# Moving the low-part split of one weight unit in four from VectorE to ScalarE plus an accumulating GpSimd DMA, with new handshakes around the weight ring

A Trainium2 kernel in raw Bass, reviewed for correctness before it was run.

## The reference

~~~python
import math
import jax
import jax.numpy as jnp
from jax import lax
import numpy as np
D_MODEL = 2048
BATCH = 1
SEQ = 256
DEPTH = 1
RET_QK_DIM = 128
RET_V_DIM = 256
RET_HEADS = D_MODEL // RET_V_DIM
RET_QK_WIDTH = RET_HEADS * RET_QK_DIM
RET_WIDTH = RET_HEADS * RET_V_DIM
CHUNK = 128
DIFF_HEAD_DIM = 128
DIFF_V_DIM = 2 * DIFF_HEAD_DIM
DIFF_HEADS = D_MODEL // DIFF_V_DIM
DIFF_QK_WIDTH = DIFF_HEADS * 2 * DIFF_HEAD_DIM
DIFF_WIDTH = DIFF_HEADS * DIFF_V_DIM
Q_BLOCK = 128
ROPE_THETA = 10000.0
NORM_EPS = 1e-6
SUBLN_EPS = 1e-5
SPLIT_SIZES = (RET_QK_WIDTH, RET_QK_WIDTH, RET_WIDTH, RET_WIDTH,
               DIFF_QK_WIDTH, DIFF_QK_WIDTH, DIFF_WIDTH, DIFF_WIDTH,
               D_MODEL, D_MODEL)
SPLIT_POINTS = tuple(int(v) for v in np.cumsum(SPLIT_SIZES)[:-1])
IN_WIDTH = int(sum(SPLIT_SIZES))
kernel_name = 'hybrid_retention_diffattn_gated_block'
def rmsnorm(x, w, eps):
    xf = x.astype(jnp.float32)
    y = xf * lax.rsqrt(jnp.mean(xf * xf, axis=-1, keepdims=True) + eps)
    if w is not None:
        y = y * w.astype(jnp.float32)
    return y.astype(x.dtype)
def rotary_tables(pos, inv_freq, dtype):
    ang = pos[:, None] * inv_freq[None, :]
    emb = jnp.concatenate([ang, ang], axis=-1)
    return jnp.cos(emb).astype(dtype)[:, None, :], jnp.sin(emb).astype(dtype)[:, None, :]
def rotate_half(x):
    x1, x2 = jnp.split(x, 2, axis=-1)
    return jnp.concatenate([-x2, x1], axis=-1)
def apply_rotary(x, cos, sin):
    return x * cos + rotate_half(x) * sin
def retention(q, k, v):
    b, s, h, dk = q.shape
    dv = v.shape[-1]
    n = s // CHUNK
    log_gamma = jnp.log1p(-jnp.exp2(-5.0 - jnp.arange(h, dtype=jnp.float32)))
    qc = q.reshape(b, n, CHUNK, h, dk)
    kc = k.reshape(b, n, CHUNK, h, dk)
    vc = v.reshape(b, n, CHUNK, h, dv)
    idx = jnp.arange(CHUNK, dtype=jnp.float32)
    rel = idx[:, None] - idx[None, :]
    decay_mask = jnp.where(rel >= 0.0,
                           jnp.exp(log_gamma[:, None, None] * jnp.maximum(rel, 0.0)[None]),
                           0.0)
    scores = jnp.einsum('bnqhd,bnkhd->bnhqk', qc, kc) * decay_mask
    o_intra = jnp.einsum('bnhqk,bnkhe->bnqhe', scores, vc)
    zeta = jnp.exp(log_gamma[None, :] * (CHUNK - 1.0 - idx)[:, None])
    kv = jnp.einsum('bnkhd,bnkhe->bnhde', kc, vc * zeta[:, :, None])
    chunk_decay = jnp.exp(log_gamma * CHUNK)[:, None, None]
    def step(state, kv_i):
        return state * chunk_decay + kv_i, state
    init = jnp.zeros((b, h, dk, dv), kv.dtype)
    _, prev = lax.scan(step, init, jnp.moveaxis(kv, 1, 0))
    prev = jnp.moveaxis(prev, 0, 1)
    xi = jnp.exp(log_gamma[None, :] * (idx + 1.0)[:, None])
    o_cross = jnp.einsum('bnqhd,bnhde->bnqhe', qc, prev) * xi[:, :, None]
    return (o_intra + o_cross).reshape(b, s, h, dv)
def diff_attention(q, k, v, lam):
    b, s, h, _, d = q.shape
    n = s // Q_BLOCK
    qb = (q * (d ** -0.5)).reshape(b, n, Q_BLOCK, h, 2, d)
    qb = jnp.moveaxis(qb, 1, 0)
    key_pos = jnp.arange(s)
    def block(args):
        q_blk, i = args
        q_pos = i * Q_BLOCK + jnp.arange(Q_BLOCK)
        scores = jnp.einsum('bqhcd,bkhcd->bhcqk', q_blk, k).astype(jnp.float32)
        causal = key_pos[None, :] <= q_pos[:, None]
        scores = jnp.where(causal, scores, -jnp.inf)
        probs = jax.nn.softmax(scores, axis=-1)
        attn = probs[:, :, 0] - lam * probs[:, :, 1]
        return jnp.einsum('bhqk,bkhe->bqhe', attn.astype(v.dtype), v)
    out = lax.map(block, (qb, jnp.arange(n)))
    return jnp.moveaxis(out, 0, 1).reshape(b, s, h, 2 * d)
def setup_inputs(seed: int = 0) -> dict:
    key = jax.random.key(seed)
    ks = jax.random.split(key, 12)
    f32 = jnp.float32
    x = jax.random.normal(ks[0], (BATCH, SEQ, D_MODEL), f32)
    norm_w = 1.0 + 0.02 * jax.random.normal(ks[1], (DEPTH, D_MODEL), f32)
    w_in = jax.random.normal(ks[2], (DEPTH, D_MODEL, IN_WIDTH), f32) * D_MODEL ** -0.5
    w_ret_up = jax.random.normal(ks[3], (DEPTH, RET_WIDTH, D_MODEL), f32) * RET_WIDTH ** -0.5
    w_diff_up = jax.random.normal(ks[4], (DEPTH, DIFF_WIDTH, D_MODEL), f32) * DIFF_WIDTH ** -0.5
    w_out = jax.random.normal(ks[5], (DEPTH, D_MODEL, D_MODEL), f32) * D_MODEL ** -0.5
    lambda_q1 = 0.1 * jax.random.normal(ks[6], (DEPTH, DIFF_HEAD_DIM), f32)
    lambda_k1 = 0.1 * jax.random.normal(ks[7], (DEPTH, DIFF_HEAD_DIM), f32)
    lambda_q2 = 0.1 * jax.random.normal(ks[8], (DEPTH, DIFF_HEAD_DIM), f32)
    lambda_k2 = 0.1 * jax.random.normal(ks[9], (DEPTH, DIFF_HEAD_DIM), f32)
    subln_w = 1.0 + 0.02 * jax.random.normal(ks[10], (DEPTH, DIFF_V_DIM), f32)
    final_norm_w = 1.0 + 0.02 * jax.random.normal(ks[11], (D_MODEL,), f32)
    return {'x': x, 'norm_w': norm_w, 'w_in': w_in, 'w_ret_up': w_ret_up,
            'w_diff_up': w_diff_up, 'w_out': w_out, 'lambda_q1': lambda_q1,
            'lambda_k1': lambda_k1, 'lambda_q2': lambda_q2, 'lambda_k2': lambda_k2,
            'subln_w': subln_w, 'final_norm_w': final_norm_w}
def reference(x, norm_w, w_in, w_ret_up, w_diff_up, w_out, lambda_q1, lambda_k1,
              lambda_q2, lambda_k2, subln_w, final_norm_w):
    b, s, _ = x.shape
    pos = jnp.arange(s, dtype=jnp.float32)
    ret_inv_freq = jnp.exp(-math.log(10000.0) * jnp.linspace(0.0, 1.0, RET_QK_DIM // 2, dtype=jnp.float32))
    rope_inv_freq = ROPE_THETA ** (-jnp.arange(0, DIFF_HEAD_DIM, 2, dtype=jnp.float32) / DIFF_HEAD_DIM)
    ret_cos, ret_sin = rotary_tables(pos, ret_inv_freq, x.dtype)
    rope_cos, rope_sin = rotary_tables(pos, rope_inv_freq, x.dtype)
    h = x
    for l in range(DEPTH):
        xn = rmsnorm(h, norm_w[l], NORM_EPS)
        proj = xn @ w_in[l]
        (rq, rk, rv, rz, dq, dk, dv, dz, g_ret, g_diff) = jnp.split(proj, SPLIT_POINTS, axis=-1)
        rq = apply_rotary(rq.reshape(b, s, RET_HEADS, RET_QK_DIM), ret_cos, ret_sin)
        rk = apply_rotary(rk.reshape(b, s, RET_HEADS, RET_QK_DIM) * (RET_QK_DIM ** -0.5), ret_cos, ret_sin)
        rv = rv.reshape(b, s, RET_HEADS, RET_V_DIM)
        o_ret = retention(rq, rk, rv).astype(h.dtype)
        o_ret = rmsnorm(o_ret, None, NORM_EPS).reshape(b, s, RET_WIDTH)
        o_ret = o_ret * jax.nn.silu(rz)
        dq = apply_rotary(dq.reshape(b, s, 2 * DIFF_HEADS, DIFF_HEAD_DIM), rope_cos, rope_sin)
        dk = apply_rotary(dk.reshape(b, s, 2 * DIFF_HEADS, DIFF_HEAD_DIM), rope_cos, rope_sin)
        dq = dq.reshape(b, s, DIFF_HEADS, 2, DIFF_HEAD_DIM)
        dk = dk.reshape(b, s, DIFF_HEADS, 2, DIFF_HEAD_DIM)
        dv = dv.reshape(b, s, DIFF_HEADS, DIFF_V_DIM)
        lam_init = 0.8 - 0.6 * math.exp(-0.3 * l)
        lam = (jnp.exp(jnp.sum(lambda_q1[l].astype(jnp.float32) * lambda_k1[l].astype(jnp.float32)))
               - jnp.exp(jnp.sum(lambda_q2[l].astype(jnp.float32) * lambda_k2[l].astype(jnp.float32)))
               + lam_init)
        o_diff = diff_attention(dq, dk, dv, lam).astype(h.dtype)
        o_diff = rmsnorm(o_diff, subln_w[l], SUBLN_EPS) * (1.0 - lam_init)
        o_diff = o_diff.reshape(b, s, DIFF_WIDTH) * jax.nn.silu(dz)
        mixed = (jax.nn.sigmoid(g_ret) * (o_ret @ w_ret_up[l])
                 + jax.nn.sigmoid(g_diff) * (o_diff @ w_diff_up[l]))
        h = h + mixed @ w_out[l]
    return rmsnorm(h, final_norm_w, NORM_EPS)
_drawn_inputs = setup_inputs
def setup_inputs(seed=0):
    import zlib
    import numpy as np
    out = dict(_drawn_inputs(seed))
    spreads = {}
    factors = {'norm_w': 3.48,
     'lambda_q1': 30.988,
     'lambda_q2': 4.15,
     'lambda_k2': 5.648,
     'subln_w': 22.432,
     'final_norm_w': 8.457,
     'lambda_k1': 2.671}
    for name, (base, spread) in spreads.items():
        noise = np.random.default_rng([zlib.crc32(name.encode()), seed]).standard_normal(out[name].shape)
        drawn = base * np.exp(spread * noise) if base else spread * noise
        out[name] = jnp.asarray(drawn.astype(out[name].dtype))
    for name, factor in factors.items():
        out[name] = (out[name] * factor).astype(out[name].dtype)
    return out
~~~

## The kernel before

This version passed the check below.

Parts that the change does not touch are left out, as marked.

~~~python
from contextlib import ExitStack
import numpy as np
import concourse.bass as bass
from concourse import mybir
P = 128
F32 = mybir.dt.float32
F32R = mybir.dt.float32r
ALU = mybir.AluOpType
ACT = mybir.ActivationFunctionType
AX_X = mybir.AxisListType.X
TOKENS, D = 256, 2048
BLOCKS = TOKENS // P
KT = D // P
COLS = 512
KU = 2
UNITS = KT // KU
RING = 4
AHEAD = 3
GROUPS_D = D // COLS
HALF = COLS // 2
QK = 128
V = 256
HEADS = D // V
QT = COLS // QK
RQ, RK, RV, RZ = 0, 1024, 2048, 4096
DQ, DK, DV, DZ = 6144, 8192, 10240, 12288
G_RET, G_DIFF = 14336, 16384
LAM_INIT = 0.2
NORM_EPS, SUBLN_EPS = 1e-6, 1e-5
MOST_NEGATIVE = -3.4028234663852886e38
RET_ITS, RET_G = 2, 8
UP_ITS, UP_G = 2, 2
DIFF_ITS, DIFF_G = 4, 5
U_RET = 0
U_UP = U_RET + RET_ITS * RET_G * UNITS
U_DIFF = U_UP + UP_ITS * UP_G * UNITS
U_TAIL = U_DIFF + DIFF_ITS * DIFF_G * UNITS
U_OUT = U_TAIL + GROUPS_D * UNITS
U_END = U_OUT + GROUPS_D * UNITS
X_HALVES = 2
X_NORM_STEPS = 3
FIRST = UNITS - AHEAD
HALVED = 4
ROTATE_Q, ROTATE_K = (13, 10), (17, 16)
SQUARE = 32
STRIPS = P // SQUARE
TURN = 16 * STRIPS
WARM_UPS = 8
TURN_LAG = AHEAD + RING + 1
def first_order():
    for g in range(3):
        yield g, 0
    for u in range(1, UNITS // 2):
        for g in range(2):
            yield g, u
    for g in range(2):
        for u in range(UNITS // 2, UNITS):
            yield g, u
    for u in range(1, UNITS):
        yield 2, u
ORDER = tuple(first_order())
X_PAIR_AT = {ORDER.index((0, j)): j for j in range(UNITS)}
def unit_at(n):
    return ORDER[n] if n < len(ORDER) else (n // UNITS, n % UNITS)
def weight_groups():
    for it in range(RET_ITS):
        for first, step in ((RQ, COLS), (RK, COLS), (RZ, 2 * COLS), (RZ + COLS, 2 * COLS), (RV, 2 * COLS),
                            (RV + COLS, 2 * COLS), (G_RET, 2 * COLS), (G_RET + COLS, 2 * COLS)):
            yield "in", it * step + first
    for j in range(GROUPS_D):
        yield "ret_up", j * COLS
    for it in range(DIFF_ITS):
        for first in (DQ, DK, DZ, DV, G_DIFF):
            yield "in", it * COLS + first
    for name in ("diff_up", "out"):
        for j in range(GROUPS_D):
            yield name, j * COLS
def ret_uses(it, j):
    return it * 4 + (1 + j)
def up_uses(it, j):
    return it + (9 + j)
def diff_uses_low(it, j):
    return it * 2 + (11 + j)
def diff_uses_high(it, j):
    return it * 4 + (9 + j)
def ret_turns(it, j):
# ... lines 87 to 97 left out
def build(nc, x, x_t, norm_w, w_in, w_ret_up, w_diff_up, w_out, lambda_q1, lambda_k1, lambda_q2,
# ... lines 99 to 102 left out
    with ExitStack() as ctx:
        def sb(name, shape, dt=F32):
            return ctx.enter_context(nc.sbuf_tensor(name, shape, dt))
        def sem(name):
            return ctx.enter_context(nc.semaphore(name))
        raw = sb("raw", [P, RING, KU, COLS])
        w_hi = sb("w_hi", [P, RING, KU, COLS], F32R)
        w_lo = sb("w_lo", [P, RING, KU, COLS], F32R)
        xt_hi = sb("xt_hi", [P, KT, TOKENS], F32R)
        xt_lo = sb("xt_lo", [P, KT, TOKENS], F32R)
# ... lines 113 to 148 left out
        inv_sum = sb("inv_sum", [P, 2, 4])
        h_ss = sb("h_ss", [P, BLOCKS, GROUPS_D + 1])
        h_most = sb("h_most", [P, BLOCKS])
        h_more = sb("h_more", [P, BLOCKS])
        h_sum = sb("h_sum", [P, BLOCKS])
        h_ms = sb("h_ms", [P, BLOCKS])
        h_rstd = sb("h_rstd", [P, BLOCKS])
        xt_raw = mixed[:, :, :].rearrange("p b n -> p (b n)").rearrange("p (k t) -> p k t", k=KT)
        bank = [ctx.enter_context(nc.psum_tensor(f"bank{b}", [P, COLS], F32)) for b in range(8)]
        xt_landed = [sem(f"xt_landed{j}") for j in range(UNITS)]
        norm_w_landed = sem("norm_w_landed")
        x_landed = sem("x_landed")
        rope_landed = [sem("ret_rope_landed"), sem("diff_rope_landed")]
        decay_landed = sem("decay_landed")
        lambda_landed = sem("lambda_landed")
        tables_landed = sem("tables_landed")
        first_x_landed = sem("first_x_landed")
        half_landed = [sem(f"half_landed{n}") for n in range(HALVED)]
        half_hi_ready = sem("half_hi_ready")
        raw_landed = [sem(f"raw_landed{s}") for s in range(RING)]
        hi_ready = sem("hi_ready")
        units_split = sem("units_split")
        units_done = sem("units_done")
        filled = [sem(f"filled{b}") for b in range(8)]
        drained = [sem(f"drained{b}") for b in range(8)]
        ones_ready = sem("ones_ready")
        pool_consts_ready = sem("pool_consts_ready")
        x_norm_step = sem("x_norm_step")
        rope_ready = sem("rope_ready")
        xt_hi_ready = sem("xt_hi_ready")
        xt_lo_ready = sem("xt_lo_ready")
        x_squared = sem("x_squared")
        lam_step = sem("lam_step")
        sub_ready = sem("sub_ready")
        neg_lam_ready = sem("neg_lam_ready")
        rot_parts = sem("rot_parts")
        rot_ready = sem("rot_ready")
        z_sigmoid = sem("z_sigmoid")
        z_weighted = sem("z_weighted")
        squares_done = sem("squares_done")
        ms_ready = sem("ms_ready")
        rstd_ready = sem("rstd_ready")
        ot_hi_ready = sem("ot_hi_ready")
# ... lines 192 to 244 left out
            return t[:, :, b * P:(b + 1) * P].rearrange("p m (i r) -> p m i r", r=SQUARE)
        def by_heads(strips):
            return strips.rearrange("p (i m r) -> p m i r", m=QT, r=SQUARE)
        def right_strips(b):
            return zs[:, b, COLS:2 * COLS]
        def right_whole(b, m):
            return right_strips(b).rearrange("p (i m r) -> p m i r", m=QT, r=SQUARE)[:, m, :, :]
        def left_strips(b):
            return normed[:, b, :, :, :].rearrange("p e b t -> p (e b t)")
        def load_x_t(eng, j, pairs):
            ks = slice(KU * j, KU * (j + pairs))
            eng.dma_start(xt_raw[:, ks, :], x_t[:, ks, :]).then_inc(xt_landed[j], 16)
        def load_rope(eng, kinds, landed):
            eng.dma_start(rope_sb[:, kinds, :, :], rope[kinds].rearrange("s (b p) c -> p s b c", p=P)) \
               .then_inc(landed, 16)
        block = ctx.enter_context(nc.Block())
        @block.sync
        def _(sp):
            def load_unit(w, n, u, col):
                s = n % RING
                sp.wait_ge(units_split, 2 * (n + 1))
                if n == 0:
                    sp.dma_start(xt_raw[:, 0, :], x_t[:, 0, :]).then_inc(first_x_landed, 16)
                    sp.dma_start(raw[:, s, 0, :], w[:, 0, col:col + COLS]).then_inc(half_landed[0], 16)
                    sp.dma_start(xt_raw[:, 1:KU, :], x_t[:, 1:KU, :]).then_inc(xt_landed[0], 16)
                    sp.dma_start(raw[:, s, 1:KU, :], w[:, 1:KU, col:col + COLS]).then_inc(raw_landed[s], 16)
                elif n < HALVED:
                    k = u * KU
                    sp.dma_start(raw[:, s, 0, :], w[:, k, col:col + COLS]).then_inc(half_landed[n], 16)
                    sp.dma_start(raw[:, s, 1:KU, :], w[:, k + 1:k + KU, col:col + COLS]).then_inc(raw_landed[s], 16)
                else:
                    sp.dma_start(raw[:, s, :, :], w[:, u * KU:(u + 1) * KU, col:col + COLS]) \
                      .then_inc(raw_landed[s], 16)
            def turn(slot, event, dst, size):
                sp.wait_ge(squares_ready[slot], event + 1)
                for i in range(STRIPS):
                    rows = slice(i * SQUARE, (i + 1) * SQUARE)
                    sp.dma_start(dst[:, i, :], squares_t[rows, slot, 0:STRIPS * size].rearrange("c (j e) -> c j e", j=STRIPS)) \
                      .then_inc(turned[slot], 16)
            def turn_right(b, event):
                turn(b, event, right_strips(b).rearrange("p (i e) -> p i e", i=STRIPS), P)
            def turn_left(b, event):
                turn(b, event, left_strips(b).rearrange("p (i e) -> p i e", i=STRIPS), P)
            def turn_head(m, event, head):
                if head >= 2:
                    sp.wait_ge(ot_lo_ready, head - 1)
                turn(m % 2, event, rot[:, m % 2, :].rearrange("p (i e) -> p i e", i=STRIPS), P)
            def turn_attn(a, event):
                turn(a, event, attn_t(a).rearrange("p (i e) -> p i e", i=STRIPS), 3 * SQUARE)
            def turn_mixed(j, b):
                if j:
                    sp.wait_ge(mt_lo_ready, 2 * j)
                turn(b, tail_turns(j), rot[:, b, :].rearrange("p (i e) -> p i e", i=STRIPS), P)
            groups = tuple(weight_groups())
            for turn_of in range(len(groups)):
                for n in range(turn_of * UNITS, (turn_of + 1) * UNITS):
                    g, u = unit_at(n)
                    name, col = groups[g]
                    behind = n - TURN_LAG
                    if U_RET <= behind < U_UP:
                        it, s = (behind - U_RET) // (RET_G * UNITS), (behind - U_RET) % (RET_G * UNITS)
                        if s in (ROTATE_Q[it], ROTATE_Q[it] + 1):
                            turn_right(s - ROTATE_Q[it], ret_turns(it, 0))
                        if s in (ROTATE_K[it], ROTATE_K[it] + 1):
                            turn_left(s - ROTATE_K[it], ret_turns(it, 1))
                        if s in (45, 46, 53, 54):
                            m = {45: 0, 46: 1, 53: 2, 54: 3}[s]
                            turn_head(m, ret_turns(it, 2 + m // 2), it * 4 + m)
                    if U_DIFF <= behind < U_TAIL:
                        it, s = (behind - U_DIFF) // (DIFF_G * UNITS), (behind - U_DIFF) % (DIFF_G * UNITS)
                        if s in (8, 9):
# ... lines 316 to 329 left out
                    if n in (8, 10):
                        load_x_t(sp, n - 4, 2)
                    load_unit(weight[name], n, u, col)
                    if n in (11, 12):
                        b = n - 11
                        sp.dma_start(gate[:, b, :], x[b * P:(b + 1) * P, :]).then_inc(x_landed, 16)
                    if n == 13:
                        load_rope(sp, slice(0, 1), rope_landed[0])
                    if n == 33:
                        load_rope(sp, slice(1, 3), rope_landed[1])
                    if n == 19:
                        sp.wait_ge(x_squared, BLOCKS)
                        sp.dma_start(decay_sb, decay).then_inc(decay_landed, 16)
                    if n == 34:
                        sp.dma_start(sub08[:, :], subln_w.broadcast_to([P, V])).then_inc(tables_landed, 16)
                        sp.dma_start(causal_sb[:], causal).then_inc(tables_landed, 16)
                    if n == 35:
                        for i, row in enumerate((lambda_q1, lambda_k1, lambda_q2, lambda_k2)):
                            sp.dma_start(lam_row(i), row.broadcast_to([P, P])).then_inc(lambda_landed, 16)
            for b in range(BLOCKS):
                for i in range(GROUPS_D // 2):
                    sp.wait_ge(y_even, b * (GROUPS_D // 2) + i + 1)
                    sp.wait_ge(y_odd, b * (GROUPS_D // 2) + i + 1)
                    cols = slice(2 * i * COLS, 2 * (i + 1) * COLS)
                    sp.dma_start(out[b * P:(b + 1) * P, cols], mixed[:, b, cols]).then_inc(stored, 16)
            sp.wait_ge(stored, 16 * BLOCKS * (GROUPS_D // 2))
        @block.gpsimd
        def _(pool):
            pool.memset(ones[:], 1.0).then_inc(ones_ready, 1)
            pool.memset(minus_half[:], -0.5).then_inc(pool_consts_ready, 1)
            pool.memset(eps_sb[:, 0:2], NORM_EPS).then_inc(pool_consts_ready, 1)
            pool.memset(eps_sb[:, 2:4], SUBLN_EPS).then_inc(pool_consts_ready, 1)
            pool.wait_ge(pool_consts_ready, 3)
            pool.wait_ge(x_squared, BLOCKS)
            pool.tensor_tensor(x_sum[:, :], x_part[:, 0, :], x_part[:, 1, :], ALU.add).then_inc(x_norm_step, 1)
            pool.wait_ge(x_norm_step, 1)
            pool.tensor_scalar(x_ms[:, :], x_sum[:, :], 1.0 / D, NORM_EPS, ALU.mult, ALU.add) \
                .then_inc(x_norm_step, 1)
            pool.wait_ge(x_norm_step, 2)
            pool.tensor_tensor(x_rstd[:, :], x_ms[:, :], minus_half[:, :], ALU.pow).then_inc(x_norm_step, 1)
            pool.wait_ge(x_norm_step, X_NORM_STEPS)
            for kinds, landed in ((slice(0, 1), rope_landed[0]), (slice(1, 3), rope_landed[1])):
                pool.wait_ge(landed, 16)
                for b in range(BLOCKS):
                    pool.tensor_scalar(rope_sb[:, kinds, b, :], rope_sb[:, kinds, b, :], x_rstd[:, b:b + 1], 1.0,
                                       ALU.mult, ALU.mult).then_inc(rope_ready, 1)
            def head_rstd(count, m, eps):
                pool.wait_ge(squares_done, count + 1)
                pool.tensor_tensor(ms[:, m % 2, :], ss[:, m % 2, :], eps, ALU.add) \
                    .then_inc(ms_ready, 1)
                pool.wait_ge(ms_ready, count + 1)
                pool.tensor_tensor(rstd[:, m % 2, :], ms[:, m % 2, :], minus_half[:, :], ALU.pow) \
                    .then_inc(rstd_ready, 1)
            for it in range(RET_ITS):
                for m in range(4):
                    head_rstd(it * 4 + m, m, eps_sb[:, 0:2])
            for it in range(DIFF_ITS):
                pool.wait_ge(sub_ready, 1)
                for b in range(BLOCKS):
                    pool.wait_ge(drained[b], diff_uses_low(it, 0) + 1)
                    z = zs[:, b, 0:COLS].rearrange("p (a e) -> p a e", a=2)
                    pool.tensor_tensor(z, z, sub08[:, :].unsqueeze(1).broadcast_to([P, 2, V]), ALU.mult) \
                        .then_inc(z_weighted, 1)
                for a in range(2):
                    head_rstd(it * 2 + (HEADS + a), a, eps_sb[:, 2:4])
            pool.wait_ge(x_again, 32)
            for j in range(GROUPS_D - 1):
                cols = slice(j * COLS, (j + 1) * COLS)
                for b in range(BLOCKS):
                    pool.wait_ge(h_ready, 2 * j + b + 1)
                    pool.tensor_tensor(mixed[:, b, cols], gate[:, b, cols], zs[:, :, :].rearrange("p b n -> p (b n)")[:, cols],
                                       ALU.mult).then_inc(h_weighted, 1)
            for b in range(BLOCKS):
                pool.wait_ge(h_norm_step, 4 * b + 5)
                pool.tensor_tensor(h_rstd[:, b:b + 1], h_ms[:, b:b + 1], minus_half[:, 0:1], ALU.pow) \
                    .then_inc(h_norm_step, 1)
        @block.scalar
        def _(act):
            act.dma_start(norm_col[:, :], norm_w).then_inc(norm_w_landed, 16)
            act.wait_ge(pool_consts_ready, 3)
            act.activation(warm[:, :], minus_half[:, :], ACT.Sigmoid)
            def split_hi(n, u):
                s = u % RING
                act.wait_ge(units_done, n + 1)
                act.wait_ge(raw_landed[s], (n - s) * 4 + 16)
                act.activation(w_hi[:, s, :, :], raw[:, s, :, :], ACT.Copy).then_inc(hi_ready, 1)
            def group_done(n_last):
                act.wait_ge(units_done, n_last + (RING + 1))
            def sigmoid_z(n_last, banks, half):
                group_done(n_last)
                for b in range(BLOCKS):
                    act.activation(zs[:, b, half * COLS:(half + 1) * COLS], bank[banks + b][:, :], ACT.Sigmoid,
                                   scale=x_rstd[:, b:b + 1]) \
                       .then_inc(z_sigmoid, 1)
            def read_v(n_last, banks, half):
                group_done(n_last)
                for b in range(BLOCKS):
                    act.activation(v_hi[:, b, half * COLS:(half + 1) * COLS], bank[banks + b][:, :], ACT.Copy,
                                   scale=x_rstd[:, b:b + 1]) \
                       .then_inc(v_hi_ready, 1)
            def read_keys_hi(a, src, dst):
                act.activation(dst, src, ACT.Copy).then_inc(keys_hi_ready, 1)
            def sigmoid_gate(n_last, banks, dst, col):
                group_done(n_last)
                for b in range(BLOCKS):
                    act.activation(dst[:, b, col:col + COLS], bank[banks + b][:, :], ACT.Sigmoid,
                                   scale=x_rstd[:, b:b + 1]) \
                       .then_inc(drained[banks + b], 1)
            def squares(m, fills):
                act.wait_ge(filled[6 + m % 2], fills + 1)
                for b in range(BLOCKS):
                    last = act.activation(junk[:, m % 2, b * V:(b + 1) * V], bank[6 + m % 2][:, b * V:(b + 1) * V], ACT.Square,
                                          scale=V ** -0.5, accum_out=ss[:, m % 2, b:b + 1])
                last.then_inc(squares_done, 1)
            def round_strips(dst, strips, b, event, ready):
                act.wait_ge(turned[b], TURN * (event + 1))
                act.activation(rows_of(dst, b), by_heads(strips), ACT.Copy).then_inc(ready, 1)
            def copy_left(b):
                act.activation(left_whole[:, :, :].rearrange("p m (i r) -> p m i r", r=SQUARE), by_heads(left_strips(b)), ACT.Copy) \
                   .then_inc(left_whole_ready, 1)
            def read_ot_hi(m, head, event):
                act.wait_ge(turned[m % 2], TURN * (event + 1))
                act.activation(ot_hi[:, head * 2:head * 2 + 2, :].rearrange("p k (b i r) -> p (k b) i r", b=BLOCKS, i=STRIPS),
                               head_t(m), ACT.Copy) \
                   .then_inc(ot_hi_ready, 1)
            def xt_hi_tile(k):
                act.activation(xt_hi[:, k, :], xt_raw[:, k, :], ACT.Copy, scale=norm_col[:, k:k + 1]) \
                   .then_inc(xt_hi_ready, 1)
            def square_x(b):
# ... lines 459 to 466 left out
            act.wait_ge(half_landed[0], 16)
            act.activation(w_hi[:, 0, 0, :], raw[:, 0, 0, :], ACT.Copy).then_inc(half_hi_ready, 1)
            act.wait_ge(xt_landed[0], 16)
            for k in range(1, KU):
                xt_hi_tile(k)
            act.wait_ge(raw_landed[0], 16)
            act.activation(w_hi[:, 0, 1:KU, :], raw[:, 0, 1:KU, :], ACT.Copy).then_inc(hi_ready, 1)
            def xt_hi_pair(j):
                act.wait_ge(xt_landed[xt_chunk(j)], 16)
                for k in range(KU * j, KU * (j + 1)):
                    xt_hi_tile(k)
            for n in range(1, HALVED):
# ... lines 479 to 481 left out
                act.wait_ge(half_landed[n], 16)
                act.activation(w_hi[:, n, 0, :], raw[:, n, 0, :], ACT.Copy).then_inc(half_hi_ready, 1)
                if n in X_PAIR_AT:
                    for k in range(KU * X_PAIR_AT[n] + 1, KU * (X_PAIR_AT[n] + 1)):
                        xt_hi_tile(k)
                act.wait_ge(raw_landed[n], 16)
                act.activation(w_hi[:, n, 1:KU, :], raw[:, n, 1:KU, :], ACT.Copy).then_inc(hi_ready, 1)
            for n in range(HALVED, UNITS):
                if n in X_PAIR_AT:
# ... lines 491 to 575 left out
            def read_mt_hi(j, half):
                for b in range(BLOCKS):
                    act.wait_ge(turned[b], TURN * (tail_turns(j) + 1))
                k = 4 * j + 2 * half
                act.activation(by_strips(xt_hi[:, k:k + 2, :]), mixed_t(half), ACT.Copy) \
                   .then_inc(mt_hi_ready, 1)
            def square_h(j, b):
# ... lines 583 to 586 left out
                act.activation(junk[:, b, col - j * COLS:], gate[:, b, col:(j + 1) * COLS], ACT.Square,
                               accum_out=h_ss[:, b, slot:slot + 1]).then_inc(h_squared, 1)
            for s in range(FIRST, 2 * GROUPS_D * UNITS):
                if U_TAIL + s + AHEAD < U_END:
                    split_hi(U_TAIL + s + AHEAD, (s + AHEAD) % UNITS)
                g, u = s // UNITS, s % UNITS
                if 1 <= g <= GROUPS_D and u == 4:
                    read_mt_hi(g - 1, 0)
                    read_mt_hi(g - 1, 1)
                if g == GROUPS_D and u == 5:
                    act.wait_ge(mixed_ready, 2 * GROUPS_D)
                    act.dma_start(gate[:, :, :], x.rearrange("(b p) n -> p b n", p=P)).then_inc(x_again, 16)
                    act.dma_start(zs[:, :, :].rearrange("p b n -> p (b n)"), final_norm_w.rearrange("(a n) -> a n", a=1).broadcast_to([P, D])) \
                       .then_inc(x_again, 16)
                if g > GROUPS_D and u == 1:
                    for b in range(BLOCKS):
                        square_h(g - GROUPS_D - 1, b)
            for b in range(BLOCKS):
                square_h(GROUPS_D - 1, b)
                act.wait_ge(h_weighted, 2 * (GROUPS_D - 1))
                act.wait_ge(h_norm_step, 4 * b + 6)
                for c in (1, 2):
                    y = mixed[:, b, c * COLS:(c + 1) * COLS]
                    act.activation(y, y, ACT.Copy, scale=h_rstd[:, b:b + 1]).then_inc(y_odd, 1)
        @block.vector
        def _(dve):
            dve.sem_inc(units_split, 2 * RING)
            for b in range(8):
                dve.sem_inc(drained[b], 1)
            def split_lo(n, u):
                s = u % RING
                dve.wait_ge(hi_ready, n + 1)
                dve.tensor_tensor(w_lo[:, s, :, :], raw[:, s, :, :], w_hi[:, s, :, :].bitcast(F32), ALU.subtract) \
                   .then_inc(units_split, 2)
            def group_done(n_last):
                dve.wait_ge(units_done, n_last + (RING + 1))
            def turn_squares(slot, event, src, size, mixed_up, words_apart):
                if event:
                    dve.wait_ge(turned[slot], TURN * event)
                to = squares_t[:, slot, 0:STRIPS * size]
                to = to.rearrange("p (j c n) -> p j n c", j=STRIPS, c=SQUARE) if words_apart \
                    else to.rearrange("p (j n c) -> p j n c", j=STRIPS, c=SQUARE)
                src = src.rearrange("p (n j c) -> p j n c", c=SQUARE, j=STRIPS) if mixed_up \
                    else src.rearrange("p (n c j) -> p j n c", c=SQUARE, j=STRIPS)
                dve.transpose(to, src).then_inc(squares_ready[slot], 1)
            def rotate(kind, r, banks, uses, b, event):
                if b == 1:
                    dve.wait_ge(squares_ready[0], event + 1)
                elif event:
                    dve.wait_ge(squares_ready[1], event)
                src = bank[banks + b]
                cos = rope_sb[:, kind, b, 0:64].unsqueeze(1).broadcast_to([P, 2 * QT, 64])
                sin = rope_sb[:, kind, b, 64:192].rearrange("p (s d) -> p s d", s=2).unsqueeze(1) \
# ... lines 640 to 647 left out
                dve.wait_ge(drained[banks + b], uses + 1)
                dve.tensor_tensor(rot[:, 0, :], rot[:, 0, :], rot[:, 1, :], ALU.add).then_inc(rot_ready, 1)
                dve.wait_ge(rot_ready, r + 1)
                turn_squares(b, event, rot[:, 0, :], P, True, False)
# ... lines 652 to 658 left out
            def read_keys_lo(count, src, hi, dst):
                dve.wait_ge(keys_hi_ready, count + 1)
                dve.tensor_tensor(dst, src, hi.bitcast(F32), ALU.subtract).then_inc(keys_lo_ready, 1)
            def strips_rest(dst, hi, strips, b, hi_ready, count, ready):
                dve.wait_ge(hi_ready, count + 1)
                dve.tensor_tensor(rows_of(dst, b), by_heads(strips), rows_of(hi, b).bitcast(F32), ALU.subtract) \
                   .then_inc(ready, 1)
# ... lines 666 to 695 left out
            dve.tensor_tensor(w_lo[:, 0, 0, :], raw[:, 0, 0, :], w_hi[:, 0, 0, :].bitcast(F32), ALU.subtract) \
               .then_inc(units_split, 1)
            for k in range(1, KU):
                xt_lo_tile(k)
            dve.wait_ge(hi_ready, 1)
            dve.tensor_tensor(w_lo[:, 0, 1:KU, :], raw[:, 0, 1:KU, :], w_hi[:, 0, 1:KU, :].bitcast(F32), ALU.subtract) \
               .then_inc(units_split, 1)
            for n in range(1, HALVED):
                if n in X_PAIR_AT:
                    xt_lo_tile(KU * X_PAIR_AT[n])
                dve.wait_ge(half_hi_ready, n + 1)
                dve.tensor_tensor(w_lo[:, n, 0, :], raw[:, n, 0, :], w_hi[:, n, 0, :].bitcast(F32), ALU.subtract) \
                   .then_inc(units_split, 1)
                if n in X_PAIR_AT:
                    for k in range(KU * X_PAIR_AT[n] + 1, KU * (X_PAIR_AT[n] + 1)):
                        xt_lo_tile(k)
                dve.wait_ge(hi_ready, n + 1)
                dve.tensor_tensor(w_lo[:, n, 1:KU, :], raw[:, n, 1:KU, :], w_hi[:, n, 1:KU, :].bitcast(F32), ALU.subtract) \
                   .then_inc(units_split, 1)
            for n in range(HALVED, UNITS):
                if n in X_PAIR_AT:
# ... lines 717 to 792 left out
            dve.scalar_tensor_tensor(out=neg_lam[:, :], in0=lam_exp[:, 1:2], scalar=-LAM_INIT, in1=lam_exp[:, 0:1],
                                     op0=ALU.add, op1=ALU.subtract).then_inc(neg_lam_ready, 1)
            for it in range(DIFF_ITS):
                n0 = it * (DIFF_G * UNITS) + U_DIFF
                for s in range(FIRST, FIRST + DIFF_G * UNITS):
# ... lines 798 to 831 left out
                    if s in (26, 28):
# ... lines 833 to 844 left out
                        dve.scalar_tensor_tensor(out=attn_of(a)[:, 0:2 * P], in0=p[:, 2 * P:4 * P],
                                                 scalar=inv_sum[:, a, 1:2], in1=p[:, 0:2 * P],
                                                 op0=ALU.mult, op1=ALU.add).then_inc(comb_step, 1)
                        dve.wait_ge(comb_step, step + 4)
                        dve.scalar_tensor_tensor(out=attn_of(a)[:, 2 * P:3 * P], in0=p[:, 5 * P:6 * P],
                                                 scalar=inv_sum[:, a, 3:4], in1=p[:, 4 * P:5 * P],
                                                 op0=ALU.mult, op1=ALU.add).then_inc(attn_ready, 1)
                        dve.wait_ge(attn_ready, it * 2 + (a + 1))
                        turn_squares(a, diff_turns(it, 2), attn_of(a), 3 * SQUARE, False, False)
# ... lines 854 to 885 left out
            def add_residual(j, b):
                cols = slice(j * COLS, (j + 1) * COLS)
                bk = tail_banks(j) + b
                dve.tensor_tensor(gate[:, b, cols], gate[:, b, cols], bank[bk][:, :], ALU.add).then_inc(h_ready, 1)
                dve.wait_ge(h_ready, 2 * j + b + 1)
                dve.sem_inc(drained[bk], 1)
# ... lines 892 to 911 left out
            dve.wait_ge(h_squared, 2 * j)
            dve.tensor_reduce(h_sum[:, :], h_ss[:, :, 0:j], AX_X, ALU.add).then_inc(h_norm_step, 1)
            dve.wait_ge(h_norm_step, 1)
            dve.tensor_scalar(h_most[:, :], h_sum[:, :], 1.0 / D, NORM_EPS, ALU.mult, ALU.add).then_inc(h_norm_step, 1)
            for b in range(BLOCKS):
                dve.wait_ge(filled[tail_banks(j) + b], 2)
# ... lines 918 to 926 left out
                dve.wait_ge(h_squared, 2 * j + b + 1)
                dve.tensor_scalar(h_ms[:, b:b + 1], h_ss[:, b, j + 1:j + 2], 1.0 / D, h_more[:, b:b + 1], ALU.mult, ALU.add) \
                   .then_inc(h_norm_step, 1)
                if b == 0:
# ... lines 931 to 937 left out
        def _(pe):
            pe.wait_ge(ones_ready, 1)
            for i in range(WARM_UPS):
                pe.matmul(bank[7][:, 0:P], ones[:, :], ones[:, :], start=True, stop=True)
            pe.sem_inc(units_done, RING)
            for b in range(8):
                pe.sem_inc(filled[b], 1)
            def start_group(banks, uses):
                for b in range(BLOCKS):
                    pe.wait_ge(drained[banks + b], uses)
            def tile_by_pass(n, k, kk, banks):
                if n in X_PAIR_AT:
                    pe.wait_ge(xt_hi_ready, k + 1)
                pe.wait_ge(hi_ready if kk else half_hi_ready, n + 1)
                for b in range(BLOCKS):
                    pe.matmul(bank[banks + b][:, :], xt_hi[:, k, b * P:(b + 1) * P], w_hi[:, n, kk, :], start=k == 0, stop=False)
                if n in X_PAIR_AT:
                    pe.wait_ge(xt_lo_ready, k + 1)
                for b in range(BLOCKS):
                    pe.matmul(bank[banks + b][:, :], xt_lo[:, k, b * P:(b + 1) * P], w_hi[:, n, kk, :], start=False, stop=False)
                pe.wait_ge(units_split, 2 * n + (2 * RING + 1 + kk))
                for b in range(BLOCKS):
                    mm = pe.matmul(bank[banks + b][:, :], xt_hi[:, k, b * P:(b + 1) * P], w_lo[:, n, kk, :], start=False, stop=False)
                return mm
            def unit(n, u, banks, left_hi, left_lo):
                for kk in range(KU):
                    if n < HALVED:
                        mm = tile_by_pass(n, KU * u + kk, kk, banks)
                        continue
                    if n in X_PAIR_AT:
                        pe.wait_ge(xt_lo_ready, KU * u + kk + 1)
                    if kk == 0:
                        pe.wait_ge(units_split, 2 * n + (2 * RING + 2))
                    for b in range(BLOCKS):
                        mm = three_passes(n % RING, u, kk, banks + b, b, left_hi, left_lo)
                mm.then_inc(units_done, 1)
            def three_passes(s, u, kk, bk, b, left_hi, left_lo):
                k = u * KU + kk
                hi, lo = left_hi[:, k, b * P:(b + 1) * P], left_lo[:, k, b * P:(b + 1) * P]
                pe.matmul(bank[bk][:, :], hi, w_hi[:, s, kk, :], start=k == 0, stop=False)
                pe.matmul(bank[bk][:, :], hi, w_lo[:, s, kk, :], start=False, stop=False)
                return pe.matmul(bank[bk][:, :], lo, w_hi[:, s, kk, :], start=False, stop=k == KT - 1)
            def keys_by_v(dst, a, x, b, v_col, start, stop):
                hi, lo = keys_hi(a)[:, x * P:(x + 1) * P], keys_lo(a)[:, x * P:(x + 1) * P]
                cols = slice(v_col, v_col + V)
                pe.matmul(dst, hi, v_hi[:, b, cols], start=start, stop=False)
                pe.matmul(dst, hi, v_lo[:, b, cols], start=False, stop=False)
                return pe.matmul(dst, lo, v_hi[:, b, cols], start=False, stop=stop)
            def weights_by_v(dst, a, v_col, q0k0, q1k0, q1k1):
                keys_by_v(dst[:, 0:V], a, q0k0, 0, v_col, True, True)
                keys_by_v(dst[:, V:2 * V], a, q1k0, 0, v_col, True, False)
                return keys_by_v(dst[:, V:2 * V], a, q1k1, 1, v_col, False, True)
            def scores(dst, m, left_block, b0, b1):
                left, right = slice(left_block * P, (left_block + 1) * P), slice(b0 * P, b1 * P)
                pe.matmul(dst, left_hi[:, m, left], right_hi[:, m, right], start=True, stop=False)
                pe.matmul(dst, left_hi[:, m, left], right_lo[:, m, right], start=False, stop=False)
                return pe.matmul(dst, left_lo[:, m, left], right_hi[:, m, right], start=False, stop=True)
            for it in range(RET_ITS):
                n0 = it * (RET_G * UNITS) + U_RET
                for s in range(RET_G * UNITS):
                    g, u = unit_at(s) if it == 0 else (s // UNITS, s % UNITS)
                    banks = 4 if it == 0 and g == 2 else 2 * (g % 2)
                    if u == 0:
                        start_group(banks, 1 if banks == 4 else ret_uses(it, g // 2))
# ... lines 1002 to 1071 left out
            for b in range(BLOCKS):
                for u in range(UNITS - RING, UNITS):
                    if b == 0:
                        pe.wait_ge(units_split, 2 * (U_END - UNITS + u + (RING + 1)))
                    for kk in range(KU):
                        mm = three_passes(u % RING, u, kk, tail_banks(GROUPS_D - 1) + b, b, xt_hi, xt_lo)
# ... lines 1078 to 1097 left out
_INS = ["x", "x_t", "norm_w", "w_in", "w_ret_up", "w_diff_up", "w_out", "lambda_q1", "lambda_k1", "lambda_q2",
        "lambda_k2", "subln_w", "final_norm_w"]
def kernel(**inputs):
# ... lines 1101 to 1116 left out
    args = [nc.dram_tensor(f"{n}_dram", a.shape, mybir.dt.from_np(a.dtype), kind="ExternalInput").ap()
            for n, a in arrays.items()]
    out = nc.dram_tensor("out_dram", (TOKENS, D), F32, kind="ExternalOutput").ap()
# ... lines 1120 to 1123 left out
~~~

## The change

The kernel splits each fp32 weight unit into a float32r high part and a float32r remainder, and VectorE computes every remainder with a subtraction. The change relieves VectorE on every fourth unit from 43 on. ScalarE writes the negated high part into `w_lo`, and a GpSimd-issued DMA then adds `raw` onto it, which leaves the same remainder. The semaphores `minus_hi_ready` and `rest_added` order the new steps, while VectorE still advances `units_split` so that existing counts hold.

~~~diff
--- before.py
+++ after.py
@@ -46,8 +46,9 @@
 STRIPS = P // SQUARE
 TURN = 16 * STRIPS
 WARM_UPS = 8
 TURN_LAG = AHEAD + RING + 1
+ADDED_FROM, ADDED_STEP = 43, 4
 def first_order():
     for g in range(3):
         yield g, 0
     for u in range(1, UNITS // 2):
@@ -61,8 +62,12 @@
 ORDER = tuple(first_order())
 X_PAIR_AT = {ORDER.index((0, j)): j for j in range(UNITS)}
 def unit_at(n):
     return ORDER[n] if n < len(ORDER) else (n // UNITS, n % UNITS)
+def is_added(n):
+    return n >= ADDED_FROM and n < U_END - UNITS and (n - ADDED_FROM) % ADDED_STEP == 0
+def added_before(n):
+    return sum(is_added(i) for i in range(n))
 def weight_groups():
     for it in range(RET_ITS):
         for first, step in ((RQ, COLS), (RK, COLS), (RZ, 2 * COLS), (RZ + COLS, 2 * COLS), (RV, 2 * COLS),
                             (RV + COLS, 2 * COLS), (G_RET, 2 * COLS), (G_RET + COLS, 2 * COLS)):
@@ -166,8 +171,10 @@
         half_landed = [sem(f"half_landed{n}") for n in range(HALVED)]
         half_hi_ready = sem("half_hi_ready")
         raw_landed = [sem(f"raw_landed{s}") for s in range(RING)]
         hi_ready = sem("hi_ready")
+        minus_hi_ready = sem("minus_hi_ready")
+        rest_added = sem("rest_added")
         units_split = sem("units_split")
         units_done = sem("units_done")
         filled = [sem(f"filled{b}") for b in range(8)]
         drained = [sem(f"drained{b}") for b in range(8)]
@@ -262,8 +269,10 @@
         def _(sp):
             def load_unit(w, n, u, col):
                 s = n % RING
                 sp.wait_ge(units_split, 2 * (n + 1))
+                if is_added(n - RING):
+                    sp.wait_ge(rest_added, 16 * (added_before(n - RING) + 1))
                 if n == 0:
                     sp.dma_start(xt_raw[:, 0, :], x_t[:, 0, :]).then_inc(first_x_landed, 16)
                     sp.dma_start(raw[:, s, 0, :], w[:, 0, col:col + COLS]).then_inc(half_landed[0], 16)
                     sp.dma_start(xt_raw[:, 1:KU, :], x_t[:, 1:KU, :]).then_inc(xt_landed[0], 16)
@@ -372,8 +381,16 @@
                 pool.wait_ge(landed, 16)
                 for b in range(BLOCKS):
                     pool.tensor_scalar(rope_sb[:, kinds, b, :], rope_sb[:, kinds, b, :], x_rstd[:, b:b + 1], 1.0,
                                        ALU.mult, ALU.mult).then_inc(rope_ready, 1)
+            added = [n for n in range(U_END) if is_added(n)]
+            state = {"next": 0}
+            def add_rests(until):
+                while state["next"] < len(added) and added[state["next"]] < until:
+                    n = added[state["next"]]
+                    pool.wait_ge(minus_hi_ready, state["next"] + 1)
+                    pool.dma_start(w_lo[:, n % RING, :, :], raw[:, n % RING, :, :], accum_op=ALU.add).then_inc(rest_added, 16)
+                    state["next"] += 1
             def head_rstd(count, m, eps):
                 pool.wait_ge(squares_done, count + 1)
                 pool.tensor_tensor(ms[:, m % 2, :], ss[:, m % 2, :], eps, ALU.add) \
                     .then_inc(ms_ready, 1)
@@ -381,18 +398,22 @@
                 pool.tensor_tensor(rstd[:, m % 2, :], ms[:, m % 2, :], minus_half[:, :], ALU.pow) \
                     .then_inc(rstd_ready, 1)
             for it in range(RET_ITS):
                 for m in range(4):
+                    add_rests(it * RET_G * UNITS + 45 + 8 * (m // 2) + FIRST - 5)
                     head_rstd(it * 4 + m, m, eps_sb[:, 0:2])
             for it in range(DIFF_ITS):
+                add_rests(U_DIFF + it * DIFF_G * UNITS + 28)
                 pool.wait_ge(sub_ready, 1)
                 for b in range(BLOCKS):
                     pool.wait_ge(drained[b], diff_uses_low(it, 0) + 1)
                     z = zs[:, b, 0:COLS].rearrange("p (a e) -> p a e", a=2)
                     pool.tensor_tensor(z, z, sub08[:, :].unsqueeze(1).broadcast_to([P, 2, V]), ALU.mult) \
                         .then_inc(z_weighted, 1)
+                add_rests(U_DIFF + it * DIFF_G * UNITS + 36)
                 for a in range(2):
                     head_rstd(it * 2 + (HEADS + a), a, eps_sb[:, 2:4])
+            add_rests(U_END)
             pool.wait_ge(x_again, 32)
             for j in range(GROUPS_D - 1):
                 cols = slice(j * COLS, (j + 1) * COLS)
                 for b in range(BLOCKS):
@@ -412,8 +433,10 @@
                 s = u % RING
                 act.wait_ge(units_done, n + 1)
                 act.wait_ge(raw_landed[s], (n - s) * 4 + 16)
                 act.activation(w_hi[:, s, :, :], raw[:, s, :, :], ACT.Copy).then_inc(hi_ready, 1)
+                if is_added(n):
+                    act.activation(w_lo[:, s, :, :], raw[:, s, :, :], ACT.Copy, scale=-1.0).then_inc(minus_hi_ready, 1)
             def group_done(n_last):
                 act.wait_ge(units_done, n_last + (RING + 1))
             def sigmoid_z(n_last, banks, half):
                 group_done(n_last)
@@ -614,8 +637,12 @@
             for b in range(8):
                 dve.sem_inc(drained[b], 1)
             def split_lo(n, u):
                 s = u % RING
+                if is_added(n):
+                    dve.wait_ge(hi_ready, n + 1)
+                    dve.sem_inc(units_split, 2)
+                    return
                 dve.wait_ge(hi_ready, n + 1)
                 dve.tensor_tensor(w_lo[:, s, :, :], raw[:, s, :, :], w_hi[:, s, :, :].bitcast(F32), ALU.subtract) \
                    .then_inc(units_split, 2)
             def group_done(n_last):
@@ -967,8 +994,10 @@
                     if n in X_PAIR_AT:
                         pe.wait_ge(xt_lo_ready, KU * u + kk + 1)
                     if kk == 0:
                         pe.wait_ge(units_split, 2 * n + (2 * RING + 2))
+                    if kk == 0 and is_added(n):
+                        pe.wait_ge(rest_added, 16 * (added_before(n) + 1))
                     for b in range(BLOCKS):
                         mm = three_passes(n % RING, u, kk, banks + b, b, left_hi, left_lo)
                 mm.then_inc(units_done, 1)
             def three_passes(s, u, kk, bk, b, left_hi, left_lo):
~~~

## The check

The check is the build for the chip, then a run in the instruction-level simulator with its race detector on. The run must end, and the outputs must be finite and agree with the reference within bounds. The ways it can end:

A. it passes
B. a data race: two accesses to the same memory (SBUF, PSUM or DRAM) that nothing orders, a PSUM bank conflict among them
C. a semaphore race: a wait that different increments can meet, or an increment or clear that is not ordered with a wait and can change what the wait sees
D. deadlock or hang: instructions wait on each other for ever, whether the build finds the cycle, the simulator stops, or the run times out
E. NaN or inf turns up in an output or on the way
F. wrong values: finite, but they differ from the reference by more than the check allows
G. a read of memory that was never written or still holds another tile's data, or an access out of bounds
H. the build refuses the kernel: no space, an operand or instruction that the hardware rules do not allow, or a check of the builder such as low-precision accumulation
I. the chip stops the program with an error

## The review, before the run

**Which units.** U_UP = 128, U_DIFF = 160, U_TAIL = 320, U_OUT = 352 and U_END = 384. `is_added` selects 43, 47, …, 375, which is 84 units. `ADDED_STEP` equals `RING`, so all of them use slot 3. The last group (376–383), whose final four units bypass `unit`, is excluded.

**`w_lo` slot 3.** ScalarE writes -hi after `act.wait_ge(units_done, n + 1)`, so PE has finished unit n-4. The DMA follows `minus_hi_ready`. PE waits `rest_added >= 16 * (added_before(n) + 1)` before reading. Unit 379 returns to VectorE, which reaches it through `hi_ready` and therefore through PE's completion of 375. The data path is safe.

**`raw` slot 3.** The reload of n+4 waits for both `units_split` and `rest_added`. The first covers ScalarE's high-part read, through VectorE's wait on `hi_ready`. The second covers the negated read and the DMA read. Unit 379 also waits, because `is_added(375)` holds. Safe.

**`rest_added`.** Accumulate k+1 needs ScalarE's write for n+4. That needs PE to finish n, and PE waited for accumulate k. Two accumulates are never in flight together, so a multiple of 16 is unambiguous. Safe.

**`units_split`.** This deserves the least trust. Previously, after the initial credit, every increment was attached to a VectorE subtraction, and these complete in order. An added unit now runs:

`dve.wait_ge(hi_ready, n + 1)`
`dve.sem_inc(units_split, 2)`

The subtraction for n-1 may still be in flight at that point. Waiting on ScalarE's `hi_ready` does not wait for it. `hi_ready` for n depends on PE finishing n-4 and on a load gated by the split of n-4. Neither chain includes the split of n-1.

With n = 43, `units_split` is 8 + 2·42 = 92 after unit 41. The subtraction for 42 raises it to 94, and so can the bare increment for 43. PE's wait for unit 42 is 2·42 + 10 = 94, and SP's wait to load unit 46 is 2·47 = 94. Either increment can satisfy them. PE could then read `w_lo` slot 2, or SP could overwrite `raw` slot 2, before the subtraction ends.

The Trainium skill's PSUM page states that a sequencer-only increment waits only for earlier engine work to be dispatched, not completed. The existing code respects this: `add_residual` has `dve.wait_ge(h_ready, 2 * j + b + 1)` before `dve.sem_inc(drained[bk], 1)`. The new branch has no such wait on VectorE's own preceding result. A wait for `units_split >= 2 * n + 2 * RING` before the increment would close it. Other VectorE work with its own waits may separate some pairs, but hardly all 84. The three-unit lead makes wrong data unlikely in one run, yet it is not an ordering.

**GpSimd order.** Unit 43 is added before heads 0 and 1; 47 and 51 before heads 2 and 3; 55–107 before the second retention iteration. Differential iterations add through relative unit 27 before z, then 31 and 35 before the heads. Relative 39 follows both heads, so those heads must not depend on PE finishing 39. The scheduling lines are omitted, but the 36 boundary suggests they run earlier. The final flush before `x_again` delays only `h_weighted`, and no visible weight-stream wait depends on that.

**DMA legality.** Source is F32 and destination F32R, so this both casts and accumulates. The skill's DMA page assigns both features to GpSimd, the issuer used. Whether the builder accepts the combination, or a DMA-produced float32r matmul operand, is not shown. Shapes match at [128, 2, 512].

**Numerics.** Negation commutes with round-to-nearest, so raw + (-hi) is the former remainder. The accumulate reads fully initialised bytes.

Chances: A 0.26, B 0.11, C 0.41, D 0.08, E 0.01, F 0.02, G 0.01, H 0.09, I 0.01.

Forecast: C

## The result

The version failed with a semaphore race.

~~~text
SemaphoreRace: DVE (I-3359) increments semaphore 128:units_split from 94 to 96 and is not ordered after SP (I-184)'s wait for it >= 90, which can be met by DVE (I-3349) (incremented it to 90) and also by this update: on hardware the wait may pass after either.
~~~

## The repair

A later version passed the same check. Against the failing version:

~~~diff
--- before.py
+++ after.py
@@ -634,18 +634,19 @@
         @block.vector
         def _(dve):
             dve.sem_inc(units_split, 2 * RING)
             for b in range(8):
                 dve.sem_inc(drained[b], 1)
             def split_lo(n, u):
                 s = u % RING
                 if is_added(n):
                     dve.wait_ge(hi_ready, n + 1)
+                    dve.wait_ge(units_split, 2 * (n + RING))
                     dve.sem_inc(units_split, 2)
                     return
                 dve.wait_ge(hi_ready, n + 1)
                 dve.tensor_tensor(w_lo[:, s, :, :], raw[:, s, :, :], w_hi[:, s, :, :].bitcast(F32), ALU.subtract) \
                    .then_inc(units_split, 2)
             def group_done(n_last):
                 dve.wait_ge(units_done, n_last + (RING + 1))
             def turn_squares(slot, event, src, size, mixed_up, words_apart):
                 if event:
~~~

## Why

**The count.** VectorE opens with `dve.sem_inc(units_split, 2 * RING)`, which gives 8, and each unit adds 2. After unit n the value is 2n + 10, so unit 40 gives 90, unit 41 gives 92, unit 42 gives 94 and unit 43 gives 96. `ADDED_FROM` is 43, so the step "from 94 to 96" in the message is the first added unit. Its increment is the bare `dve.sem_inc(units_split, 2)` in `split_lo`.

SP's wait is `sp.wait_ge(units_split, 2 * (n + 1))`. The value 90 gives n = 44. That is the load of unit 44 into `raw` slot 0, and it must wait for the subtraction of unit 40.

**Why either update can meet it.** The subtractions carry `.then_inc(units_split, 2)`, so each increment comes with the completion of its own work, in VectorE's order. The bare increment carries no work. Besides VectorE's dispatch order, the one wait in its branch is `dve.wait_ge(hi_ready, n + 1)`.

For unit 43 that wait needs ScalarE's copy. ScalarE needs PE to have finished unit 39 and `raw` for unit 43 to have landed. SP issued that load at `units_split >= 88`, the split of unit 39. Nothing in this chain requires the subtractions of units 40, 41 and 42 to have completed.

With the semaphore at 88, the increment for 43 can arrive first and make it 90. SP then loads unit 44 over `raw` slot 0 while the subtraction of unit 40 may still have to read it. In the simulated run unit 40 did bring the value to 90, and the late increment took it from 94 to 96. The checker objects to the order that nothing forbids.

PE's wait for unit 40 is also 2·40 + 10 = 90, and it guards the read of `w_lo` slot 0. The message names only SP's wait. The same gap exists in code at later added units, unless omitted VectorE work orders some of them.

**The repair.** Its only line is `dve.wait_ge(units_split, 2 * (n + RING))`, placed before the bare increment. For n = 43 it waits for 94, the value after unit 42. VectorE's sequencer therefore stops until the three earlier subtractions have posted their increments, and 90 can be reached only through unit 40.

This is a cure: the increment again means that all earlier splits are done. It cannot lock by itself, because the awaited increments belong to VectorE instructions earlier in code order.

**What has nothing to do with it.** The repaired version passed with `minus_hi_ready`, `rest_added`, the accumulating DMA, the GpSimd placement through `add_rests` and the negated ScalarE copy unchanged. The build, the termination, the ordering of those buffers and the values were therefore acceptable to this check. The retained wait on `hi_ready` is still one link that puts the reload of `raw` behind ScalarE's read for the high part; whether the check needs it beside `rest_added` was not run.

**Not settled.** No run shows wrong data from the failing version. The message shows one pair of updates, not how many of the 84 added units race.

## On a chip

It could do harm on a chip: the Trainium skill's page on PSUM says that a sequencer instruction's increment waits only for earlier work to be dispatched, so a bare increment can overtake queued subtractions. By the code, SP could then overwrite `raw`, or PE could read `w_lo`, before a subtraction ends. This rests on the skill page and the code; no chip run is shown.

## The review in hindsight

The review was right in both cause and letter. The deciding step was to ask what the bare increment is ordered after, and to follow the wait back: "`hi_ready` for n depends on PE finishing n-4 and on a load gated by the split of n-4." The wait it proposed, `units_split >= 2 * n + 2 * RING`, is the same expression as the repair's `2 * (n + RING)`.

One part was incomplete and one remark had no support. Its own chain reaches back only to n-4, which leaves n-3, n-2 and n-1 all open, yet it worked out only n-1 with the value 94. The tool reported n-3, at the value 90.

It also wrote "The three-unit lead makes wrong data unlikely in one run". That assumed that VectorE keeps up. When VectorE is behind and `hi_ready` already stands at 44, the subtractions of 40 to 42 can be queued while the increment goes through, and PE is then waiting on unit 40 itself. How likely that is was not run.

## What to carry to other kernels

When work moves off an engine but its increment stays behind as a bare semaphore instruction, check that the increment still follows the completion of that engine's earlier work. Per the Trainium skill's PSUM page, such an instruction follows only dispatch, so a count kept in order by attached increments can lose its order. Trace the remaining wait back to the newest unit whose completion it really implies, and test every threshold above that. A wait for the count's own previous value before the bare increment restored the order here.
